# A change to a kernel

A Trainium2 kernel in Tile. Each change is traced through the code before it is run; then its result is given, and at the end why.

## The inputs

From the reference program:

~~~python
D_MODEL = 1024
BATCH = 1
SEQ = 2048
DEPTH = 1
D_MIX = D_MODEL
ATTN_WIDTH = D_MIX // 2
SSM_WIDTH = D_MIX - ATTN_WIDTH
QK_NOPE_DIM = 128
QK_ROPE_DIM = 64
V_HEAD_DIM = 128
N_ATTN_HEADS = ATTN_WIDTH // V_HEAD_DIM
Q_RANK = D_MODEL // 4
KV_RANK = D_MODEL // 8
ROPE_THETA = 10000.0
Q_BLOCK = 128
SSM_GROUP_CH = 16
SSM_GROUPS = SSM_WIDTH // SSM_GROUP_CH
SSM_STATE = 64
DT_MIN = 1e-3
DT_MAX = 1e-1
EPS = 1e-6
SPLITS = (Q_RANK, KV_RANK, QK_ROPE_DIM, ATTN_WIDTH, SSM_WIDTH, SSM_WIDTH)
D_IN = sum(SPLITS)
kernel_name = "hymba_mla_s5_sandwich_encoder"
_drawn_inputs = setup_inputs
def setup_inputs(seed: int = 0) -> dict:
    key = jax.random.key(seed)
    ks = jax.random.split(key, 24)
    f32 = jnp.float32
    L, G, P, H = DEPTH, SSM_GROUPS, SSM_STATE, SSM_GROUP_CH
    def nrm(k, shape, std):
        return jax.random.normal(k, shape, f32) * std
    def gain(k, n):
        return 1.0 + 0.05 * jax.random.normal(k, (L, n), f32)
    x = jax.random.normal(ks[0], (BATCH, SEQ, D_MODEL), f32)
    inc = jax.random.randint(ks[1], (BATCH, SEQ), 1, 3, dtype=jnp.int32)
    positions = jnp.cumsum(inc, axis=1, dtype=jnp.int32) - 1
    n_idx = jnp.arange(P, dtype=f32)
    lam_re = -0.5 + 0.01 * jax.random.normal(ks[2], (L, 2, G, P), f32)
    lam_im = math.pi * n_idx + 0.01 * jax.random.normal(ks[3], (L, 2, G, P), f32)
    log_dt = jax.random.uniform(ks[4], (L, 2, G), f32, math.log(DT_MIN), math.log(DT_MAX))
    return {
        "x": x,
        "positions": positions,
        "pre_norm_g": gain(ks[5], D_MODEL),
        "w_in": nrm(ks[6], (L, D_MODEL, D_IN), D_MODEL ** -0.5),
        "q_norm_g": gain(ks[7], Q_RANK),
        "w_uq": nrm(ks[8], (L, Q_RANK, N_ATTN_HEADS * (QK_NOPE_DIM + QK_ROPE_DIM)), Q_RANK ** -0.5),
        "kv_norm_g": gain(ks[9], KV_RANK),
        "w_ukv": nrm(ks[10], (L, KV_RANK, N_ATTN_HEADS * (QK_NOPE_DIM + V_HEAD_DIM)), KV_RANK ** -0.5),
        "attn_out_g": gain(ks[11], ATTN_WIDTH),
        "s5_lam_re": lam_re,
        "s5_lam_im": lam_im,
        "s5_log_dt": log_dt,
        "s5_b_re": nrm(ks[12], (L, 2, G, P, H), (2.0 * H) ** -0.5),
        "s5_b_im": nrm(ks[13], (L, 2, G, P, H), (2.0 * H) ** -0.5),
        "s5_c_re": nrm(ks[14], (L, 2, G, H, P), (2.0 * P) ** -0.5),
        "s5_c_im": nrm(ks[15], (L, 2, G, H, P), (2.0 * P) ** -0.5),
        "s5_d": nrm(ks[16], (L, SSM_WIDTH), 1.0),
        "w_glu": nrm(ks[17], (L, SSM_WIDTH, SSM_WIDTH), SSM_WIDTH ** -0.5),
        "b_glu": nrm(ks[18], (L, SSM_WIDTH), 0.02),
        "ssm_out_g": gain(ks[19], SSM_WIDTH),
        "w_out": nrm(ks[20], (L, D_MIX, D_MODEL), D_MIX ** -0.5),
        "post_norm_g": gain(ks[21], D_MODEL),
    }
def setup_inputs(seed=0):
    import zlib
    import numpy as np
    out = dict(_drawn_inputs(seed))
    spreads = {}
    factors = {'s5_lam_re': 200.0,
     'b_glu': 8.0,
     'ssm_out_g': 9.221,
     'q_norm_g': 4.24,
     'attn_out_g': 4.163,
     's5_log_dt': 22.216,
     's5_b_re': 29.328,
     's5_b_im': 29.008,
     's5_c_re': 29.104,
     's5_c_im': 29.056,
     's5_lam_im': 8.0}
    for name, (base, spread) in spreads.items():
        noise = np.random.default_rng([zlib.crc32(name.encode()), seed]).standard_normal(out[name].shape)
        drawn = base * np.exp(spread * noise) if base else spread * noise
        out[name] = __import__('jax').numpy.asarray(drawn.astype(out[name].dtype))
    for name, factor in factors.items():
        out[name] = (out[name] * factor).astype(out[name].dtype)
    return out
~~~

## The kernel

This version passes the check below. Parts that the changes do not touch are left out, as marked.

~~~python
import math
from contextlib import ExitStack
import numpy as np
import concourse.bass as bass
import concourse.tile as tile
from concourse import mybir
from concourse.masks import make_identity
from concourse._compat import with_exitstack
F32 = mybir.dt.float32
F32R = mybir.dt.float32r
BF16 = mybir.dt.bfloat16
I32 = mybir.dt.int32
AF = mybir.ActivationFunctionType
ALU = mybir.AluOpType
AX = mybir.AxisListType
PSUM = bass.MemoryType.PSUM
DRAM = bass.MemoryType.DRAM
P = 128
SEQ = 2048
DM = 1024
KD = DM // P
NT = SEQ // P
NH = 4
QR = 256
ROPE = 64
HALF = ROPE // 2
NZ = 448
NG = 32
GH = 16
T = 16
EPS = 1e-6
SCALE = (128 + 64) ** -0.5
MAGIC = 1.5 * 2.0 ** 23
TWO_PI = 2.0 * math.pi
# ... lines 35 to 40 left out
GELU_C = math.sqrt(2.0 / math.pi)
GELU_A = 0.044715
BUDGET = 1560
MANUAL = {mybir.EngineType.PE, mybir.EngineType.Activation, mybir.EngineType.DVE, mybir.EngineType.Pool, mybir.EngineType.SP}
def f32(a):
    return a.bitcast(F32)
class Metered:
    def __init__(self, eng):
        self.eng, self.n = eng, 0
    def __getattr__(self, name):
        f = getattr(self.eng, name)
        def call(out, *a, **k):
            self.n += 60 + math.prod(out.shape[1:])
            return f(out, *a, **k)
        return call
class Scratch:
    def __init__(self, pool, shape, tag):
        self.pool, self.shape, self.tag = pool, list(shape), tag
    def __call__(self):
        n = math.prod(self.shape[1:])
        t = self.pool.tile([P, 32 if n <= 32 else 512], F32, tag=self.tag, name=self.tag)[:, :n]
        return t.rearrange("p (a b) -> p a b", b=self.shape[2]) if len(self.shape) == 3 else t
def reduce_angle(eng, sc, out, ang):
    k = sc()
    eng.tensor_scalar(k, ang, 1.0 / TWO_PI, MAGIC, ALU.mult, ALU.add)
    eng.tensor_scalar(k, k, MAGIC, None, ALU.subtract)
    yield
    eng.scalar_tensor_tensor(out, k, -PI_1, ang, ALU.mult, ALU.add)
    for c in (PI_2, PI_3, PI_4):
        yield
        eng.scalar_tensor_tensor(out, k, -c, out, ALU.mult, ALU.add)
    yield
def sincos(eng, sc, sin_out, cos_out, r):
# ... lines 74 to 80 left out
    yield
    s2 = sc()
    eng.scalar_tensor_tensor(s2, a, 1.0, r, ALU.add, ALU.mult)
    c = [(-1.0) ** n / math.factorial(2 * n) for n in range(1, 8)]
    eng.tensor_scalar(a, z, c[6], None, ALU.mult)
# ... lines 86 to 88 left out
    yield
    eng.scalar_tensor_tensor(sin_out, a, 1.0, s2, ALU.add, ALU.mult)
    yield
    eng.scalar_tensor_tensor(cos_out, s2, -0.5, s2, ALU.mult, ALU.mult)
    eng.tensor_scalar(cos_out, cos_out, 1.0, None, ALU.add)
    yield
def exp_of(eng, sc, pool, out, x):
# ... lines 96 to 107 left out
    e = pool.tile(sc.shape, I32, tag="expi", name="expi")
# ... lines 109 to 112 left out
def bc(ap, dims):
    return ap.to_broadcast(dims)
@with_exitstack
def tile_hymba(ctx, tc, x, pos, inv_freq, pre_g, w_in, q_g, w_uqT, w_uqr, kv_g, w_ukT, w_uv, attn_g,
# ... lines 117 to 120 left out
    V, A, G, PE, SP = nc.vector, nc.scalar, nc.gpsimd, nc.tensor, nc.sync
    xv = x.rearrange("(c s) d -> s c d", s=NT)
    ov = out.rearrange("(c s) d -> s c d", s=NT)
    dram = ctx.enter_context(tc.tile_pool(name="dram", bufs=1, space=DRAM))
    con = ctx.enter_context(tc.tile_pool(name="con", bufs=1))
    sm = ctx.enter_context(tc.tile_pool(name="sm", bufs=4))
    u_d = dram.tile([P, NT, 512], F32, tag="u_d", name="u_d")
    g_d = dram.tile([NT, P, 1024], F32, tag="g_d", name="g_d")
    z_d = dram.tile([NT, P, NZ], F32, tag="z_d", name="z_d")
    o_d = dram.tile([NT, P, 512], F32, tag="o_d", name="o_d")
    y_d = dram.tile([P, NT, 512], F32, tag="y_d", name="y_d")
    k_d = dram.tile([NG, GH, 33, GH], F32, tag="k_d", name="k_d")
    ident = con.tile([P, P], F32, tag="ident", name="ident")
    make_identity(nc, ident)
    nhalf = con.tile([P, 2], F32, tag="nhalf", name="nhalf")
    G.memset(nhalf, -0.5)
    kvg = con.tile([P, 1], F32, tag="kvg", name="kvg")
    kvgs = con.tile([P, 1], F32, tag="kvgs", name="kvgs")
    qg = con.tile([P, 2], F32, tag="qg", name="qg")
    qgs = con.tile([P, 2], F32, tag="qgs", name="qgs")
    preg = con.tile([P, KD], F32, tag="preg", name="preg")
    SP.dma_start(preg, pre_g)
    def small_consts():
        SP.dma_start(kvg, kv_g)
        V.tensor_scalar(kvgs, kvg, SCALE, None, ALU.mult)
        SP.dma_start(qg, q_g)
        V.tensor_scalar(qgs, qg, SCALE, None, ALU.mult)
    def rsqrt_of(ss, n, scale, eps=EPS):
        v = sm.tile([P, n], F32, tag=f"rv{n}", name="rv")
        r = sm.tile([P, n], F32, tag=f"rr{n}", name="rr")
        V.tensor_scalar(v, ss, scale, eps, ALU.mult, ALU.add)
        G.tensor_tensor(r, v, nhalf[:, :n], ALU.pow)
        return r
    def split(hi, lo, src, scale=None):
        if scale is None:
            A.activation(hi, src, AF.Copy)
            V.tensor_tensor(lo, src, f32(hi), ALU.subtract)
        else:
            A.activation(hi, src, AF.Copy, scale=scale)
            V.scalar_tensor_tensor(lo, src, scale, f32(hi), ALU.mult, ALU.subtract)
    def mm3(ps, ahi, alo, bhi, blo, first, last):
        PE.matmul(ps, ahi, bhi, start=first, stop=False)
        PE.matmul(ps, ahi, blo, start=False, stop=False)
        PE.matmul(ps, alo, bhi, start=False, stop=last)
    midp = ctx.enter_context(tc.tile_pool(name="mid", bufs=1, side="right"))
    ropec = midp.tile([P, NT, HALF], F32, tag="ropec", name="ropec")
    ropes = midp.tile([P, NT, 2, HALF], F32, tag="ropes", name="ropes")
# ... lines 168 to 173 left out
    tab_d = dram.tile([P, NG // 4, 4 * n_tab], F32, tag="tab_d", name="tab_d")
    def cmul3(eng2, out_ap, a1, b1, a2, b2, dims, tmp):
        V.tensor_tensor(out_ap, a1, b1, ALU.mult)
        eng2.tensor_tensor(tmp, a2, b2, ALU.mult)
        V.tensor_tensor(out_ap, out_ap, tmp, ALU.add)
    def build(vt, tmp, q_r, q_i, c1, c2, eng2):
        d = [P, 2, T, GH]
        v4 = vt.rearrange("p a (s h) -> p a s h", h=GH)
        t4 = tmp.rearrange("p a (s h) -> p a s h", h=GH)
        def q4(q):
            return bc(q.unsqueeze(1).unsqueeze(3), d)
        def c4(c):
            return bc(c.unsqueeze(2), d)
        cmul3(eng2, v4, q4(q_r), c4(c1), q4(q_i), c4(c2), d, t4)
    ph1, ph1a, ph1b, ph1g = ExitStack(), ExitStack(), ExitStack(), ExitStack()
    def pool(st, name, bufs, **kw):
        return st.enter_context(tc.tile_pool(name=name, bufs=bufs, reuse_waits="tile", **kw))
# ... lines 191 to 203 left out
    BLK = [("z", 0, NZ), ("u", 960, 512), ("ga", 448, 512), ("gs", 1472, 512)]
    wh, wl = {}, {}
    def load_raw(nm, c0, n, k):
        ring, tag = (stg, "st") if k % 4 == 3 else (s5t, "sc")
        raw = ring.tile([P, 512], F32, tag=tag, name=f"raw_{nm}{k}")
        SP.dma_start(raw[:, :n], w_in[k * P:(k + 1) * P, c0:c0 + n])
        return raw
    def split_w(nm, n, k, raw):
        if nm not in wh:
            wh[nm] = wp[nm].tile([P, KD, n], F32R, tag=f"wh_{nm}", name=f"wh_{nm}")
            wl[nm] = wp[nm].tile([P, KD, n], F32R, tag=f"wl_{nm}", name=f"wl_{nm}")
        split(wh[nm][:, k, :], wl[nm][:, k, :], raw[:, :n], preg[:, k:k + 1])
    def load_w(nm, c0, n, ks=range(KD)):
        for k in ks:
            split_w(nm, n, k, load_raw(nm, c0, n, k))
    def load_x(s):
        xt = xp.tile([P, DM], F32, tag="xt", name=f"xt{s}")
        SP.dma_start(xt, xv[s])
        return xt
    def norm_x(xt):
        junk = jp.tile([P, DM], BF16, tag="junk", name="junk")
        ss = sm.tile([P, 1], F32, tag="ss", name="ss")
        A.activation(junk, xt, AF.Square, accum_out=ss)
        r = rsqrt_of(ss, 1, 1.0 / DM)
        V.tensor_scalar(xt, xt, r, None, ALU.mult)
    def turn(xt):
        hh = hp.tile([P, KD, P], F32R, tag="hh", name="hh")
        hl = hp.tile([P, KD, P], F32R, tag="hl", name="hl")
        pts = []
        for j in range(2):
            pt = psT.tile([P, 4, P], F32, tag="pt", name="pt")
            for k in range(4):
                PE.transpose(pt[:, k, :], xt[:, (4 * j + k) * P:(4 * j + k + 1) * P], ident)
            pts.append(pt)
        for j in range(2):
            split(hh[:, 4 * j:4 * j + 4, :], hl[:, 4 * j:4 * j + 4, :], pts[j])
        return hh, hl
    def gemm(nm, n, hh, hl):
        ps = psZ.tile([P, 512], F32, tag="z", name=f"z_{nm}")
        for k in range(KD):
            mm3(ps[:, :n], hh[:, k, :], hl[:, k, :], wh[nm][:, k, :], wl[nm][:, k, :], k == 0, k == KD - 1)
        return ps
    def do_z(s, hh, hl):
        ps = gemm("z", NZ, hh, hl)
        z = stg.tile([P, 512], F32, tag="st", name="zst")
        A.activation(z[:, :NZ], ps[:, :NZ], AF.Copy)
        junk = jp.tile([P, DM], BF16, tag="junk", name="junk")
        ss = sm.tile([P, 2], F32, tag="ss2", name="ss2")
        A.activation(junk[:, :256], z[:, 0:256], AF.Square, accum_out=ss[:, 0:1])
        A.activation(junk[:, 256:384], z[:, 256:384], AF.Square, accum_out=ss[:, 1:2])
        v = sm.tile([P, 2], F32, tag="rv2", name="rv")
        r = sm.tile([P, 2], F32, tag="rr2", name="rr")
# ... lines 256 to 261 left out
    def do_u(s, hh, hl):
        ps = gemm("u", 512, hh, hl)
        st = stg.tile([P, 512], F32, tag="st", name="ust")
        A.activation(st, ps, AF.Copy)
        A.dma_start(u_d[:, s, :], st)
    def do_gate(s, nm, c, hh, hl):
        ps = gemm(nm, 512, hh, hl)
        t = stg.tile([P, 512], F32, tag="tt", name="tt", bufs=2)
        A.activation(t, ps, AF.Tanh, scale=0.5)
        st = stg.tile([P, 512], F32, tag="st", name="gst")
        V.scalar_tensor_tensor(st, t, 1.0, ps, ALU.add, ALU.mult)
        G.dma_start(g_d[s, :, c:c + 512], st)
    VM = Metered(V)
    def rope_tables():
        pi = s5p.tile([P, NT], I32, tag="pi", name="pi")
        pf = s5p.tile([P, NT], F32, tag="pf", name="pf")
        SP.dma_start(pi, pos)
        V.tensor_copy(pf, pi)
        inv = s5p.tile([P, HALF], F32, tag="inv", name="inv")
# ... lines 281 to 288 left out
    def s5_params():
        e = VM
        sc = Scratch(s5t, [P, NG], "scs")
        def new(tag, m=1):
            return s5p.tile([P, NG] + ([m] if m > 1 else []), F32, tag=tag, name=tag)
        def store(nm, ap):
            o, m = F[nm]
            G.dma_start(tab_d[:, :, o:o + 4 * m], ap.rearrange("p (q g) m -> p q (g m)", g=4))
        def neg(src, m):
            t_ = Scratch(s5t, [P, NG, m], "sc")()
            e.tensor_scalar(t_, src, -1.0, None, ALU.mult)
            return t_
# ... lines 301 to 303 left out
        for d in range(2):
            SP.dma_start(ld[64 * d:64 * d + 64, :], bc(log_dt[d:d + 1, :], [64, NG]))
        e.tensor_scalar(lr, lr, -1e-4, None, ALU.min)
        dt, a, b, r1, rT = new("dt"), new("pa"), new("pb"), new("r1"), new("rT")
# ... lines 308 to 347 left out
        while n < T:
            d = [P, NG, n]
            pr, pi_ = bc(wr[:, :, n:n + 1], d), bc(wi[:, :, n:n + 1], d)
            sr, si = wr[:, :, 1:n + 1], wi[:, :, 1:n + 1]
# ... lines 352 to 361 left out
            yield
        sg = Scratch(s5t, [P, NG, GH], "sc")
        for nm, w in (("qr", wr), ("qi", wi)):
            q = sg()
# ... lines 366 to 374 left out
        idx = s5p.tile([P, 16], F32, tag="idx", name="idx")
        G.iota(idx, [[1, 16]], base=0, channel_multiplier=0, allow_small_or_imprecise_dtypes=True)
        ep_r, ep_i = new("epr"), new("epi")
        for nm, src, m in (("b", phi, 16), ("a", ph16, 8)):
            d3 = [P, NG, m]
            sp = Scratch(s5t, d3, "sc")
            hi, lo = new("hi" + nm), new("lo" + nm)
# ... lines 382 to 398 left out
            if nm == "b":
                store("bs", so)
                store("bc", co)
            else:
                store("aa3", so)
                store("aa2", co)
# ... lines 405 to 407 left out
        br, bi = new("br", GH), new("bi", GH)
        d = [P, NG, GH]
        def cm(orr, oi, ar, ai, xr_, xi_):
            ar, ai = bc(ar.unsqueeze(2), d), bc(ai.unsqueeze(2), d)
# ... lines 412 to 442 left out
        pc = psK.tile([P, 512], F32, tag="k", name="pc")
        rawn = neg(rawi, GH)
        yield from wait_steps(1)
        for g in range(NG):
            o = pc[0:GH, g * GH:(g + 1) * GH]
            PE.matmul(o, br[:, g, :], rawr[:, g, :], start=True, stop=False)
            PE.matmul(o, bi[:, g, :], rawn[:, g, :], start=False, stop=True)
        dsk = s5p.tile([GH, NG], F32, tag="dsk", name="dsk")
        SP.dma_start(dsk, s5_d)
        yield from wait_steps(2)
        cst = sg()
        d16 = [GH, NG, GH]
        e.tensor_tensor(cst[0:GH], bc(dsk.unsqueeze(2), d16), bc(ident[0:GH, 0:GH].unsqueeze(1), d16), ALU.mult)
        e.tensor_tensor(cst[0:GH], cst[0:GH], pc[0:GH, :].rearrange("p (g h) -> p g h", g=NG), ALU.add)
        G.dma_start(k_d[:, :, 16, :].rearrange("g i h -> i g h"), cst[0:GH])
        yield
# ... lines 459 to 464 left out
    def tables():
        yield from rope_tables()
        yield from s5_params()
    gen = tables()
    def wait_steps(n):
        for _ in range(n):
            VM.n += BUDGET
            yield
    def step():
        VM.n -= BUDGET
        while VM.n < 0 and next(gen, "end") != "end":
            pass
    def blocks(ss, hs):
        for f in (lambda s, h: do_z(s, *h), lambda s, h: do_u(s, *h),
                  lambda s, h: do_gate(s, "ga", 0, *h), lambda s, h: do_gate(s, "gs", 512, *h)):
            for s, h in zip(ss, hs):
                f(s, h)
                yield
    def absorbed():
        uq = [s5t.tile([P, 512], F32, tag="sc", name=f"uqT{j}") for j in range(2)]
        ukT = s5t.tile([P, 512], F32, tag="sc", name="ukT")
# ... lines 486 to 490 left out
        for k in range(2):
            pw = psZ.tile([P, 512], F32, tag="z", name="pw")
# ... lines 493 to 497 left out
        raw = stg.tile([P, 2, 256], F32, tag="st", name="rawq")
# ... lines 499 to 513 left out
    for s in range(0, NT, 2):
        last = s + 2 == NT
        nxt = []
        blk = blocks((s, s + 1), hs)
        for n in range(4 if last else 8):
            next(blk)
            if s == 0 and n == 0:
                hs.append(turn(xs[1]))
                load_w(*BLK[1])
                small_consts()
            if not last and n == 0:
                xs = [load_x(s + 2), load_x(s + 3)]
            if s == 0 and n in (1, 3):
                load_w(*BLK[2 + n // 2])
            if not last and n in (1, 2):
                norm_x(xs[n - 1])
            if n >= 6:
# ... lines 531 to 538 left out
    kT_h = kp.tile([P, SEQ], F32R, tag="kT_h", name="kT_h")
    kT_l = kp.tile([P, SEQ], F32R, tag="kT_l", name="kT_l")
    kn_h = kp.tile([P, NT, P], F32R, tag="kn_h", name="kn_h")
    kn_l = kp.tile([P, NT, P], F32R, tag="kn_l", name="kn_l")
    krS = kp.tile([P, SEQ], F32R, tag="krS", name="krS")
    wuv = kp.tile([P, 512], F32, tag="wuv", name="wuv")
    def keys(q):
        t4 = slice(4 * q, 4 * q + 4)
        c = slice(q * 512, q * 512 + 512)
        zk = stg.tile([P, 4, P], F32, tag="st", name="zk")
        zr = stg.tile([P, 4, 2, HALF], F32, tag="st", name="zr")
# ... lines 550 to 552 left out
        kr2 = stg.tile([P, 4, 2, ROPE], F32, tag="st", name="kr2")
        kab = stg.tile([P, 2, 4, 2, HALF], F32, tag="tt", name="kab", bufs=2)
# ... lines 555 to 561 left out
        pt = psT.tile([P, 512], F32, tag="pt", name="ptk")
        pr = psZ.tile([P, 512], F32, tag="z", name="ptr")
# ... lines 564 to 572 left out
    def qprep(b, ps_pool, tg):
        qo = [None] * NH
        zq = qt_p.tile([P, 2, QR], F32, tag="zq", name="zq")
        SP.dma_start(zq, z_d[2 * b:2 * b + 2, :, 0:QR].rearrange("s c d -> c s d"))
        yield
        pt = ps_pool.tile([P, 512], F32, tag=tg, name="ptq")
        for k in range(2):
            for t in range(2):
                PE.transpose(pt[:, k * 256 + t * P:k * 256 + (t + 1) * P], zq[:, t, k * P:(k + 1) * P], ident)
        zh = qt_p.tile([P, 2, 256], F32R, tag="zh", name="zh")
        zl = qt_p.tile([P, 2, 256], F32R, tag="zl", name="zl")
        zhf, zlf = (z.rearrange("p a b -> p (a b)") for z in (zh, zl))
        A.activation(zhf, pt, AF.Copy)
        yield
        V.tensor_tensor(zlf, pt, f32(zhf), ALU.subtract)
        yield
        qd = []
        def nope(h):
            qo[h] = qp.tile([P, 4, 256], F32R, tag="qo", name=f"qo{b}_{h}")
            ps = ps_pool.tile([P, 512], F32, tag=tg, name="psq")[:, 0:256]
            w = slice(h * P, (h + 1) * P)
            for k in range(2):
                mm3(ps, wab_h[:, k, w], wab_l[:, k, w], zh[:, k, :], zl[:, k, :], k == 0, k == 1)
            A.activation(qo[h][:, 0, :], ps, AF.Copy, scale=kvgs)
            yield
            V.scalar_tensor_tensor(qo[h][:, 1, :], ps, kvgs, f32(qo[h][:, 0, :]), ALU.mult, ALU.subtract)
            yield
        def rope(t):
            s = 2 * b + t
            ps = ps_pool.tile([P, 512], F32, tag=tg, name="psr")
            w = slice(t * P, (t + 1) * P)
            for k in range(2):
                mm3(ps[:, 0:256], zh[:, k, w], zl[:, k, w], wqr_h[:, k, :], wqr_l[:, k, :], k == 0, k == 1)
            yield
            pv = ps[:, 0:256].rearrange("p (h a b) -> p h a b", h=NH, a=2)
            d = [P, NH, 2, HALF]
            ta = qt_p.tile(d, F32, tag="ta", name="ta")
            tb = qt_p.tile(d, F32, tag="tb", name="tb")
            V.tensor_tensor(ta, pv, bc(ropec[:, s, :].unsqueeze(1).unsqueeze(1), d), ALU.mult)
            V.tensor_tensor(tb, pv[:, :, ::-1, :], bc(ropes[:, s, :, :].unsqueeze(1), d), ALU.mult)
            q2 = qt_p.tile([P, NH, 2, ROPE], F32, tag="qd", name="qd", bufs=2)
            d2 = [P, NH, 2, ROPE]
            G.tensor_tensor(q2, bc(ta.rearrange("p h a b -> p h (a b)").unsqueeze(2), d2),
                            bc(tb.rearrange("p h a b -> p h (a b)").unsqueeze(2), d2), ALU.add)
            qd.append(q2)
            yield
        def rope_turn(t):
            pt = ps_pool.tile([P, NH, P], F32, tag=tg, name="ptr2")
            for h in range(NH):
                PE.transpose(pt[:, h, :], qd[t][:, h].rearrange("p a b -> p (a b)"), ident)
            w = slice(t * P, (t + 1) * P)
            for h in range(NH):
                A.activation(qo[h][:, 2, w], pt[:, h, :], AF.Copy)
            yield
            for h in range(NH):
                V.tensor_tensor(qo[h][:, 3, w], pt[:, h, :], f32(qo[h][:, 2, w]), ALU.subtract)
            yield
        for p_ in (nope(0), nope(1), rope(0), rope(1), nope(2), nope(3), rope_turn(0), rope_turn(1)):
            yield from p_
        return qo
    def both(*gens):
        out, live = [None] * len(gens), list(range(len(gens)))
        while live:
            for i in list(live):
                try:
                    next(gens[i])
                except StopIteration as e:
                    out[i] = e.value
                    live.remove(i)
        return out
    def run(g, n):
        for _ in range(n):
            next(g)
# ... lines 646 to 660 left out
    qp = pool(ph2, "qp", 6)
    ep = pool(ph2, "ep", 13)
    pp = pool(ph2, "pp", 2)
    op = pool(ph2, "op", 2)
    qt_p = pool(ph2q, "qt", 1)
    wab_h = qt_p.tile([P, 2, 512], F32R, tag="wab_h", name="wab_h")
    wab_l = qt_p.tile([P, 2, 512], F32R, tag="wab_l", name="wab_l")
    wqr_h = qt_p.tile([P, 2, 256], F32R, tag="wqr_h", name="wqr_h")
    wqr_l = qt_p.tile([P, 2, 256], F32R, tag="wqr_l", name="wqr_l")
    run(ab, 1)
    q0 = qprep(0, psZ, "z")
    next(q0)
    next(blk)
    run(ks[1], 1)
    run(ks[2], 1)
    run(ks[3], 1)
    V.tensor_scalar(wuv, wuv, kvg, None, ALU.mult)
    run(ab, 1)
    run(q0, 1)
    next(blk)
    run(q0, 1)
    run(ks[2], 1)
    run(ks[3], 1)
    run(q0, 2)
    run(q0, 2)
    run(q0, 2)
    run(ks[3], 1)
    qo0 = []
    def q0run():
        qo0.append((yield from q0))
    both(q0run())
    ph1.close()
    s1 = pool(s5x, "s1", 1, side="right")
    s2 = pool(s5x, "s2", 1, side="right")
    psS = pool(ph2, "psS", 2, space=PSUM)
    psP = pool(ph2, "psP", 2, space=PSUM)
    psA = pool(ph2, "psA", 1, space=PSUM)
    psQ = pool(ph2, "psQ", 1, space=PSUM)
    psM = pool(ph2, "psM", 2, space=PSUM)
    Gt = [s1.tile([P, 258], F32, tag=f"G{i}", name=f"G{i}") for i in range(2)]
    Xm = [s1.tile([P, 2, P], F32, tag=f"X{i}", name=f"X{i}") for i in range(2)]
    Bm = [s1.tile([P, 4, 2, 32], F32, tag=f"Bm{i}", name=f"Bm{i}") for i in range(2)]
    for t_ in Gt + Xm + Bm:
        G.memset(t_, 0.0)
    mask01 = s1.tile([P, 2, P], F32, tag="mask01", name="mask01")
    G.memset(mask01, 1.0)
    G.memset(mask01[0:64, :, P - 1:P], 0.0)
    G.memset(mask01[64:P, :, 0:1], 0.0)
    S5 = {}
    def s5_load(q):
        tb = s1.tile([P, 4 * n_tab], F32, tag="tab", name=f"tab{q}", bufs=2)
        SP.dma_start(tb, tab_d[:, q, :])
        def fld(nm, n=1):
            o, m = F[nm]
            ap = tb[:, o:o + 4 * m * n]
            return ap.rearrange("p (r g m) -> p g r m", r=n, g=4) if n > 1 else ap.rearrange("p (g m) -> p g m", g=4)
        f = dict(qr=fld("qr"), qi=fld("qi"), bt=fld("bt0", 3), bb=fld("br", 2), ct=fld("ct0", 3), aa=fld("aa0", 4),
                 bc=fld("bc"), bs=fld("bs"), rt=fld("rt"), v=[])
        f["u"] = s1.tile([P, NT, 64], F32, tag="u4", name=f"u4_{q}", bufs=2)
        SP.dma_start(f["u"], u_d[:, :, q * 64:(q + 1) * 64])
        S5[q] = f
    def ops4(tile_, q_r, q_i, c1, c2):
        d = [P, 2, T, GH]
        def q4(q):
            return bc(q.unsqueeze(1).unsqueeze(3), d)
        def c4(c):
            return bc(c.unsqueeze(2), d)
        return tile_.rearrange("p a (s h) -> p a s h", h=GH), q4(q_r), c4(c1), q4(q_i), c4(c2)
    def two(tile_, tmp, *o):
        t4, q1, c1, q2, c2 = ops4(tile_, *o)
        V.tensor_tensor(t4, q1, c1, ALU.mult)
        G.tensor_tensor(ops4(tmp, *o)[0], q2, c2, ALU.mult)
    def v_build(q, i):
        f = S5[q]
        vt = s2.tile([P, 2, 256], F32, tag="v", name="v", bufs=5)
        tmp = s2.tile([P, 2, 256], F32, tag="tmp", name="tmp", bufs=2)
        two(vt, tmp, f["qr"][:, i, :], f["qi"][:, i, :], f["ct"][:, i, 0:2, :], f["ct"][:, i, 1:3, :])
        f["v"].append(vt)
        yield
        V.tensor_tensor(vt, vt, tmp, ALU.add)
    def k_build(q):
        f = S5[q]
        bm = Bm[q % 2]
        G.tensor_copy(bm[0:64, :, :, 0:GH], f["bb"][0:64])
        G.tensor_copy(bm[64:P, :, :, GH:32], f["bb"][64:P])
        yield
        pk = psM.tile([P, 512], F32, tag="m", name="pk")
        for i in range(4):
            for ri in range(2):
                PE.matmul(pk[32 * i:32 * i + 32, 0:256], bm[:, i, ri, :], f["v"][i][:, ri, :],
                          start=ri == 0, stop=ri == 1, tile_position=(0, 32 * i))
        ks = s2.tile([P, 256], F32, tag="ks", name="ks")
        A.activation(ks, pk[:, 0:256], AF.Copy)
        yield
        for i in range(4):
            g = 4 * q + i
            SP.dma_start(k_d[g, :, 17:33, :], ks[32 * i:32 * i + GH, :])
            SP.dma_start(k_d[g, :, 0:16, :], ks[32 * i + GH:32 * i + 32, :])
        m3 = s1.tile([P, 4, 384], F32, tag="m3", name="m3", bufs=2)
        kv = k_d[4 * q:4 * q + 4].rearrange("g i l h -> i g (l h)")
        for s8 in range(8):
            SP.dma_start(m3[s8 * GH:(s8 + 1) * GH, :, :], kv[:, :, (8 - s8) * GH:(8 - s8) * GH + 384])
        f["m3"] = m3
    def group(g):
        q, i = divmod(g, 4)
        f = S5[q]
        hs = slice(i * GH, (i + 1) * GH)
        ug = s2.tile([P, T, GH], F32, tag="ug", name="ug")
        G.tensor_copy(ug, f["u"][:, :, hs])
        wt = s2.tile([P, 2, 256], F32, tag="w", name="w")
        tmp = s2.tile([P, 2, 256], F32, tag="tmp", name="tmp", bufs=2)
        two(wt, tmp, f["qr"][:, i, ::-1], f["qi"][:, i, ::-1], f["bt"][:, i, 1:3, :], f["bt"][:, i, 0:2, :])
        yield "pre"
        yield "post"
        V.tensor_tensor(wt, wt, tmp, ALU.add)
        t3 = s2.tile([P, 3, 8, 16], F32, tag="t3", name="t3")
        t3b = s2.tile([P, 3, 8, 16], F32, tag="t3b", name="t3b")
        d = [P, 3, 8, 16]
        def b4(t):
            return bc(t[:, i, :].unsqueeze(1).unsqueeze(1), d)
        G.tensor_tensor(t3, bc(f["aa"][:, i, 1:4, :].unsqueeze(3), d), b4(f["bc"]), ALU.mult)
        G.tensor_tensor(t3b, bc(f["aa"][:, i, 0:3, :].unsqueeze(3), d), b4(f["bs"]), ALU.mult)
        yield "pre"
        pu = psM.tile([P, 512], F32, tag="m", name="pu")
        ugf = ug.rearrange("p s h -> p (s h)")
        for a in range(2):
            PE.transpose(pu[:, a * P:(a + 1) * P], ugf[:, a * P:(a + 1) * P], ident)
        ut = s2.tile([P, 256], F32, tag="ut", name="ut", bufs=2)
        A.activation(ut, pu[:, 0:256], AF.Copy)
        yield "post"
        G.tensor_tensor(t3, t3, t3b, ALU.add)
        t3 = t3.rearrange("p a b c -> p a (b c)")
        yield "pre"
        pw = psM.tile([P, 512], F32, tag="m", name="pw2")
        for ri in range(2):
            for a in range(2):
                j = ri * 2 + a
                PE.transpose(pw[:, j * P:(j + 1) * P], wt[:, ri, a * P:(a + 1) * P], ident)
        wT = s2.tile([P, 512], F32, tag="wT", name="wT")
        A.activation(wT, pw, AF.Copy)
        yield "post"
        yield "pre"
        px = psM.tile([P, 512], F32, tag="m", name="px")
        for ri in range(2):
            for a in range(2):
                j = ri * 2 + a
                PE.matmul(px[:, ri * P:(ri + 1) * P], wT[:, j * P:(j + 1) * P], ut[:, a * P:(a + 1) * P],
                          start=a == 0, stop=a == 1)
        yield "post"
        x3 = px[:, 0:256].rearrange("p (a c) -> p a c", a=2)
        d = [P, 2, P]
        co, si = bc(t3[:, 1:2, :], d), t3[:, ::-2, :]
        ta = s2.tile(d, F32, tag="ta", name="ta")
        tb = s2.tile(d, F32, tag="tb", name="tb")
        V.tensor_tensor(ta, x3, co, ALU.mult)
        V.tensor_tensor(tb, x3[:, ::-1, :], si, ALU.mult)
        d0 = s2.tile(d, F32, tag="d0", name="d0")
        A.activation(d0, mask01, AF.Copy, scale=f["rt"][:, i, :])
        yield "pre"
        yield "post"
        xm, gt = Xm[g % 2], Gt[g % 2]
        V.tensor_tensor(xm[0:64, :, 0:P - 1], ta[0:64, :, 0:P - 1], tb[0:64, :, 0:P - 1], ALU.add)
        V.tensor_tensor(xm[64:P, :, 1:P], ta[64:P, :, 1:P], tb[64:P, :, 1:P], ALU.add)
        yield "pre"
        yield "post"
        xf = xm.rearrange("p a c -> p (a c)")
        df = d0.rearrange("p a c -> p (a c)")
        V.tensor_tensor_scan(gt[0:64, 2:258], df[0:64, :], xf[0:64, :], 0.0, ALU.mult, ALU.add)
        V.tensor_tensor_scan(gt[64:P, 0:256][:, ::-1], df[64:P, ::-1], xf[64:P, ::-1], 0.0, ALU.mult, ALU.add)
        yield "pre"
        yield "post"
        g3 = gt[:, 1:257].rearrange("p (a c) -> p a c", a=2)
        hc = s2.tile(d, F32, tag="hc", name="hc")
        tb2 = s2.tile(d, F32, tag="tb2", name="tb2")
        V.tensor_tensor(hc, g3, co, ALU.mult)
        V.tensor_tensor(tb2, g3[:, ::-1, :], si, ALU.mult)
        V.tensor_tensor(hc, hc, tb2, ALU.subtract)
        yield "pre"
        yield "post"
        yield "pre"
        py = psM.tile([P, 512], F32, tag="m", name="py")
        m, vt = f["m3"][:, i, :], f["v"][i]
        PE.matmul(py[:, 0:256], ut[:, 0:P], m[:, 128:384], start=True, stop=False)
        PE.matmul(py[:, 0:256], ut[:, P:256], m[:, 0:256], start=False, stop=False)
        PE.matmul(py[:, 0:256], hc[:, 0, :], vt[:, 0, :], start=False, stop=False)
        PE.matmul(py[:, 0:256], hc[:, 1, :], vt[:, 1, :], start=False, stop=True)
        if i == 0:
            f["y"] = s1.tile([P, NT, 64], F32, tag="y4", name=f"y4_{q}")
        A.activation(f["y"][:, :, hs], py[:, 0:256].rearrange("p (s h) -> p s h", h=GH), AF.Copy)
        if i == 3:
            SP.dma_start(y_d[:, :, q * 64:(q + 1) * 64], f["y"])
        yield "end"
    PERIOD, S5_0 = 7, 6
    live, extra = [], []
    def s5_pre(t):
        if t == -1:
            s5_load(0)
        if 0 <= t < 4:
            extra.append(v_build(0, t))
        if t == 4:
            extra.append(k_build(0))
        g, o = divmod(t - S5_0, PERIOD)
        if 0 <= g < NG:
            q, i = divmod(g, 4)
            if o == 0:
                live.append(group(g))
                if i == 0 and q < 7:
                    s5_load(q + 1)
            if q < 7 and o == 2:
                extra.append(v_build(q + 1, i))
            if q < 7 and i == 3 and o == 4:
                extra.append(k_build(q + 1))
        for x_ in list(extra):
            if next(x_, "end") == "end":
                extra.remove(x_)
        for x_ in live:
            next(x_)
    def s5_post(t):
        for x_ in list(live):
            if next(x_) == "end":
                live.remove(x_)
    def scores(qo, st, i):
        qt, kb = i % 2, i // 2
        w = slice(qt * P, (qt + 1) * P)
        c = slice(kb * 512, (kb + 1) * 512)
        ps = psS.tile([P, 512], F32, tag="s", name="sc")
        PE.matmul(ps, qo[:, 0, w], kT_h[:, c], start=True, stop=False)
        PE.matmul(ps, qo[:, 0, w], kT_l[:, c], start=False, stop=False)
        PE.matmul(ps, qo[:, 1, w], kT_h[:, c], start=False, stop=False)
        PE.matmul(ps, qo[:, 2, w], krS[:, c], start=False, stop=False)
        PE.matmul(ps, qo[:, 3, w], krS[:, c], start=False, stop=True)
        V.tensor_reduce(st["nm"][:, qt, kb:kb + 1], ps, AX.X, ALU.max, negate=True)
        st["s"] = ps
    def expo(st, i):
        qt, kb = i % 2, i // 2
        e = ep.tile([P, 512], F32, tag="e", name="e")
        A.activation(e, st.pop("s"), AF.Exp, bias=st["nm"][:, qt, kb:kb + 1], accum_out=st["L"][:, qt, kb:kb + 1])
        st["e"][qt, kb] = e
    def stats(st):
        nm, L = st["nm"], st["L"]
        d = [P, 2, 4]
        m = sm.tile([P, 2], F32, tag="m", name="m")
        V.tensor_reduce(m, nm, AX.X, ALU.min)
        f = sm.tile(d, F32, tag="f", name="f")
        V.tensor_tensor(f, bc(m.unsqueeze(2), d), nm, ALU.subtract)
        A.activation(f, f, AF.Exp)
        st["f"] = f
        yield
        V.tensor_tensor(L, L, f, ALU.mult)
        t = sm.tile([P, 2], F32, tag="lt", name="lt")
        V.tensor_reduce(t, L, AX.X, ALU.add)
        V.reciprocal(t, t)
        V.tensor_tensor(f, f, bc(t.unsqueeze(2), d), ALU.mult)
        yield
    def norm(st, i):
        qt, kb = i % 2, i // 2
        e = st["e"][qt, kb]
        A.activation(e, e, AF.Copy, scale=st["f"][:, qt, kb:kb + 1])
    def transp(st, j):
        pt = psP.tile([P, 2, 2, P], F32, tag="p", name="pt2")
        for kk in range(2):
            kt = 2 * j + kk
            for qt in range(2):
                o = (kt % 4) * P
                PE.transpose(pt[:, kk, qt, :], st["e"][qt, kt // 4][:, o:o + P], ident)
        hi = pp.tile([P, 512], F32R, tag="phi", name="phi")
        lo = pp.tile([P, 512], F32R, tag="plo", name="plo")
        ptf = pt.rearrange("p a b c -> p (a b c)")
        A.activation(hi, ptf, AF.Copy)
        st["p"][j] = hi, lo
        return lo, ptf, hi
    def av(st, j):
        if j == 0:
            st["av"] = psA.tile([P, 256], F32, tag="av", name="av")
        hi, lo = st["p"].pop(j)
        for kk in range(2):
            kt = 2 * j + kk
            w = slice(kk * 256, (kk + 1) * 256)
            o = st["av"]
            PE.matmul(o, kn_h[:, kt, :], hi[:, w], start=kt == 0, stop=False)
            PE.matmul(o, kn_l[:, kt, :], hi[:, w], start=False, stop=False)
            PE.matmul(o, kn_h[:, kt, :], lo[:, w], start=False, stop=kt == NT - 1)
        if j == 7:
            st["avs"] = op.tile([P, 256], F32, tag="avs", name="avs")
            A.activation(st["avs"], st["av"], AF.Copy)
    def unit_out(b, h, st):
        a = st["avs"]
        ps = psQ.tile([P, 512], F32, tag="q", name="po")
        for qt in range(2):
            PE.matmul(ps[:, qt * P:(qt + 1) * P], a[:, qt * P:(qt + 1) * P], wuv[:, h * P:(h + 1) * P], start=True, stop=True)
        o = op.tile([P, 2, P], F32, tag="o", name="o")
        A.activation(o, ps[:, 0:256].rearrange("p (a b) -> p a b", a=2), AF.Copy)
        SP.dma_start(o_d[2 * b:2 * b + 2, :, h * P:(h + 1) * P].rearrange("s c d -> c s d"), o)
    wo_h, wo_l, W3 = {}, {}, {}
    NEARLY = 7
    LD = 5
    def wout(pool, raws, k):
        wo_h[k] = pool.tile([P, DM], F32R, tag=f"woh{k}", name=f"woh{k}")
        wo_l[k] = pool.tile([P, DM], F32R, tag=f"wol{k}", name=f"wol{k}")
        raw = raws.tile([P, DM], F32, tag="raw", name="raw")
        SP.dma_start(raw, w_out[k * P:(k + 1) * P, :])
        split(wo_h[k], wo_l[k], raw, W3["ga"][:, k:k + 1])
    def out_weights():
        wp3 = ctx.enter_context(tc.tile_pool(name="wp3", bufs=1, side="right", reuse_waits="tile"))
        rawp = ctx.enter_context(tc.tile_pool(name="rawp", bufs=2, side="right", reuse_waits="tile"))
        ga = wp3.tile([P, KD], F32, tag="ga", name="ga")
        SP.dma_start(ga[:, 0:4], attn_g)
        SP.dma_start(ga[:, 4:8], ssm_g)
        V.tensor_scalar(ga[:, 0:4], ga[:, 0:4], 0.5, None, ALU.mult)
        V.tensor_scalar(ga[:, 4:8], ga[:, 4:8], 0.125, None, ALU.mult)
        halfc = wp3.tile([P, 1], F32, tag="halfc", name="halfc")
        G.memset(halfc, 0.5)
        bglu = wp3.tile([P, 512], F32, tag="bglu", name="bglu")
        SP.dma_start(bglu, bc(b_glu, [P, 512]))
        postg = wp3.tile([P, DM], F32, tag="postg", name="postg")
        SP.dma_start(postg, bc(post_g, [P, DM]))
        wg_h = wp3.tile([P, 4, 512], F32R, tag="wg_h", name="wg_h")
        wg_l = wp3.tile([P, 4, 512], F32R, tag="wg_l", name="wg_l")
        W3.update(ga=ga, bglu=bglu, postg=postg, wg_h=wg_h, wg_l=wg_l, rawp=rawp)
        for k in range(4):
            raw = rawp.tile([P, DM], F32, tag="raw", name="raw")
            SP.dma_start(raw[:, 0:512], w_glu[k * P:(k + 1) * P, :])
            split(wg_h[:, k, :], wg_l[:, k, :], raw[:, 0:512], halfc)
            yield
        for k in range(NEARLY):
            wout(wp3, rawp, k)
            yield
    units = [(b, h) for b in range(8) for h in range(NH)]
    NU = len(units)
    qo = {0: qo0[0]}
    sts = {}
    late, qb, qdone = None, None, None
    NLAG, LAG, AVLAG = 9, 11, 1
    QSTEPS = {0, 1, 2, 5, 6, 7, 8, 9, 10, 13, 14, 17, 18, 21, 22, 23, 24, 25, 26, 27}
    s5_pre(-1)
    for t in range(8 * NU + LAG + AVLAG + 2):
        n, i = divmod(t, 8)
        if n >= 1 and i == 0 and n - 1 < NU:
            run(sts[n - 1]["stats"], 1)
        m, j = divmod(t - NLAG, 8)
        if 0 <= m < NU:
            norm(sts[m], j)
        s5_pre(t)
        if n < NU:
            b, h = units[n]
            if i == 0:
                sts[n] = dict(e={}, p={}, nm=sm.tile([P, 2, 4], F32, tag="nm", name="nm"),
                              L=sm.tile([P, 2, 4], F32, tag="L", name="L"))
            scores(qo[b][h], sts[n], i)
        m, j = divmod(t - LAG, 8)
        lo = transp(sts[m], j) if 0 <= m < NU else None
        if n < NU:
            expo(sts[n], i)
            if i == 7:
                sts[n]["stats"] = stats(sts[n])
                run(sts[n]["stats"], 1)
        if lo is not None:
            V.tensor_tensor(lo[0], lo[1], f32(lo[2]), ALU.subtract)
        m, j = divmod(t - LAG - AVLAG, 8)
        if 0 <= m < NU:
            av(sts[m], j)
        m, j = divmod(t - LAG - AVLAG - 1, 8)
        if 0 <= m < NU and j == 7:
            unit_out(*units[m], sts.pop(m))
        s5_post(t)
        if n < NU and b + 1 < 8:
            k = 8 * h + i
            if k == 0:
                qb = qprep(b + 1, psQ, "q")
            if k in QSTEPS:
                try:
                    next(qb)
                except StopIteration as e_:
                    qo[b + 1] = e_.value
                    qb = None
        if n < NU and h == NH - 1 and i == 7:
            assert b == 7 or b + 1 in qo
            qo.pop(b)
        if late is None and t >= S5_0 + PERIOD * NG + 3 and b == 7:
            s5x.close()
            ph2q.close()
            late = out_weights()
        if late is not None and i % 2 == 1:
            next(late, None)
    for _ in late:
        pass
    ph2.close()
    wp4 = ctx.enter_context(tc.tile_pool(name="wp4", bufs=1, reuse_waits="tile"))
    ld = ctx.enter_context(tc.tile_pool(name="ld", bufs=LD, reuse_waits="tile"))
    tp = ctx.enter_context(tc.tile_pool(name="tp", bufs=2, reuse_waits="tile"))
    ps3 = ctx.enter_context(tc.tile_pool(name="ps3", bufs=4, space=PSUM, reuse_waits="tile"))
    psO = ctx.enter_context(tc.tile_pool(name="psO", bufs=2, space=PSUM, reuse_waits="tile"))
    bglu, postg, wg_h, wg_l = (W3[n] for n in ("bglu", "postg", "wg_h", "wg_l"))
    for k in range(NEARLY, KD):
        wout(wp4, W3["rawp"], k)
    def turned(src, n, tag):
        pts = []
        for j in range(n // 4):
            pt = ps3.tile([P, 4, P], F32, tag="t", name="t")
            for i in range(4):
                PE.transpose(pt[:, i, :], src[:, (4 * j + i) * P:(4 * j + i + 1) * P], ident)
            pts.append(pt)
        hi = tp.tile([P, n, P], F32R, tag=tag + "h", name=tag + "h")
        lo = tp.tile([P, n, P], F32R, tag=tag + "l", name=tag + "l")
        for j, pt in enumerate(pts):
            split(hi[:, 4 * j:4 * j + 4, :], lo[:, 4 * j:4 * j + 4, :], pt)
        return hi, lo
    def load(s):
        m = dict(s=s)
        for nm, n, src in (("y", 512, y_d[:, s, :]), ("o", 512, o_d[s]), ("g", DM, g_d[s]), ("x", DM, xv[s])):
            m[nm] = ld.tile([P, n], F32, tag=nm, name=nm)
            SP.dma_start(m[nm], src)
        return m
    def gelu(m):
        y = m["y"]
        t = tp.tile([P, 512], F32, tag="t", name="t")
        A.activation(t, y, AF.Square)
        V.tensor_scalar(t, t, GELU_A, 1.0, ALU.mult, ALU.add)
        V.tensor_tensor(t, t, y, ALU.mult)
        A.activation(t, t, AF.Tanh, scale=GELU_C)
        yield
        V.scalar_tensor_tensor(y, t, 1.0, y, ALU.add, ALU.mult)
        yield
    def glu(m):
        pg = ps3.tile([P, 512], F32, tag="t", name="pg")
        for k in range(4):
            mm3(pg, m["yh"][:, k, :], m["yl"][:, k, :], wg_h[:, k, :], wg_l[:, k, :], k == 0, k == 3)
        m["pg"] = pg
    def glu2(m):
        y, o, g = m["y"], m["o"], m["g"]
        ss = sm.tile([P, 2], F32, tag="ss2", name="ss2")
        v = tp.tile([P, 512], F32, tag="v", name="v")
        j = tp.tile([P, 512], BF16, tag="jk", name="jk")
        A.activation(j, o, AF.Square, accum_out=ss[:, 0:1])
        V.tensor_tensor(v, m["pg"], bglu, ALU.add)
        A.activation(v, v, AF.Tanh, scale=0.5)
        yield
        V.scalar_tensor_tensor(y, v, 1.0, y, ALU.add, ALU.mult)
        j2 = tp.tile([P, 512], BF16, tag="jk", name="jk2")
        A.activation(j2, y, AF.Square, scale=0.25, accum_out=ss[:, 1:2])
        yield
        r = rsqrt_of(ss, 2, 1.0 / 512)
        V.scalar_tensor_tensor(g[:, 0:512], o, r[:, 0:1], g[:, 0:512], ALU.mult, ALU.mult)
        V.scalar_tensor_tensor(g[:, 512:1024], y, r[:, 1:2], g[:, 512:1024], ALU.mult, ALU.mult)
        yield
    def wout_mm(m, j):
        if j == 0:
            m["po"] = psO.tile([P, DM], F32, tag="o", name="po")
        c = slice(j * 512, (j + 1) * 512)
        for k in range(KD):
            mm3(m["po"][:, c], m["ah"][:, k, :], m["al"][:, k, :], wo_h[k][:, c], wo_l[k][:, c], k == 0, k == KD - 1)
    def post(m):
        sq = tp.tile([P, DM], BF16, tag="sq", name="sq", bufs=1)
        s_ = sm.tile([P, 1], F32, tag="ss", name="ss")
        A.activation(sq, m["po"], AF.Square, accum_out=s_)
        r = rsqrt_of(s_, 1, 1.0 / DM)
        yield
        res = tp.tile([P, DM], F32, tag="res", name="res")
        V.scalar_tensor_tensor(res, m["po"], r, postg, ALU.mult, ALU.mult)
        yield
        V.tensor_tensor(res, res, m["x"], ALU.add)
        SP.dma_start(ov[m["s"]], res)
        yield
    def stage(g):
        if g is not None:
            next(g)
    ms = {0: load(0), 1: load(1)}
    for n in range(NT + 3):
        m0, m1, m2, m3_ = (ms.get(n - k) if 0 <= n - k < NT else None for k in range(4))
        if m1:
            glu(m1)
        p_ = post(m3_) if m3_ else None
        g0 = gelu(m0) if m0 else None
        g1 = glu2(m1) if m1 else None
        stage(p_)
        stage(g0)
# ... lines 1137 to 1153 left out
_OUTS = [((SEQ, DM), "float32")]
def layout(i):
# ... lines 1156 to 1159 left out
    return {
# ... lines 1161 to 1171 left out
        "attn_g": c(i["attn_out_g"][0].reshape(4, P).T),
        "lam_re": c(i["s5_lam_re"][0].transpose(0, 2, 1).reshape(P, NG)),
        "lam_im": c(i["s5_lam_im"][0].transpose(0, 2, 1).reshape(P, NG)),
        "log_dt": c(i["s5_log_dt"][0]),
        "b_re": c(i["s5_b_re"][0].transpose(0, 2, 1, 3).reshape(P, NG, GH)),
        "b_im": c(i["s5_b_im"][0].transpose(0, 2, 1, 3).reshape(P, NG, GH)),
        "c_re": c(i["s5_c_re"][0].transpose(0, 3, 1, 2).reshape(P, NG, GH)),
        "c_im": c(i["s5_c_im"][0].transpose(0, 3, 1, 2).reshape(P, NG, GH)),
        "s5_d": c(i["s5_d"][0].reshape(NG, GH).T),
        "w_glu": c(i["w_glu"][0]),
        "b_glu": c(i["b_glu"][0].reshape(1, 512)),
# ... lines 1183 to 1186 left out
def build(nc, arrays, dbg=None):
    args = [nc.dram_tensor(f"in_{k}_dram", a.shape, mybir.dt.from_np(a.dtype), kind="ExternalInput").ap()
            for k, a in arrays.items()]
    outs = [nc.dram_tensor(f"out_{i}_dram", shape, mybir.dt.from_np(np.dtype(dtype)), kind="ExternalOutput").ap()
            for i, (shape, dtype) in enumerate(_OUTS)]
    with tile.TileContext(nc) as tc:
        tile_hymba(tc, *args, *outs, dbg=dbg)
def kernel(**inputs):
    import concourse.bacc as _bacc
    from concourse.bass_utils import run_bass_kernel_spmd as _run
    arrays = layout({k: np.asarray(v) for k, v in inputs.items()})
    nc = _bacc.Bacc("TRN2", target_bir_lowering=False, num_devices=1)
    build(nc, arrays)
    r = _run(nc, [{f"in_{k}_dram": a for k, a in arrays.items()}], core_ids=[0])
    return r.results[0]["out_0_dram"].reshape(1, SEQ, DM)
~~~

## The check

Each version is built for the chip and then run in the instruction-level simulator with its race detector on. The run must end, and the outputs must be finite and agree with the reference within bounds. A version can fail by a data race, a semaphore race, a deadlock, NaN or inf, wrong values, a read of memory that it has not written, or a refusal by the build. The simulator fills memory that was never written with NaN and refuses most reads of bytes that still belong to an earlier tile. Tile gives a tile its slot at its first write; tiles of one tag take their slots in the order in which the code first writes them, while other ready work may be reordered; a deadlock over slots is found when the kernel is built.

## Change 1, to the kernel above

~~~diff
--- before.py
+++ after.py
@@ -737,7 +737,7 @@
         two(vt, tmp, f["qr"][:, i, :], f["qi"][:, i, :], f["ct"][:, i, 0:2, :], f["ct"][:, i, 1:3, :])
         f["v"].append(vt)
         yield
-        V.tensor_tensor(vt, vt, tmp, ALU.add)
+        G.tensor_tensor(vt, vt, tmp, ALU.add)
     def k_build(q):
         f = S5[q]
         bm = Bm[q % 2]
@@ -772,8 +772,10 @@
         two(wt, tmp, f["qr"][:, i, ::-1], f["qi"][:, i, ::-1], f["bt"][:, i, 1:3, :], f["bt"][:, i, 0:2, :])
         yield "pre"
         yield "post"
-        V.tensor_tensor(wt, wt, tmp, ALU.add)
-        t3 = s2.tile([P, 3, 8, 16], F32, tag="t3", name="t3")
+        G.tensor_tensor(wt, wt, tmp, ALU.add)
+        yield "pre"
+        yield "post"
+        t3 = s2.tile([P, 3, 8, 16], F32, tag="t3", name="t3", bufs=2)
         t3b = s2.tile([P, 3, 8, 16], F32, tag="t3b", name="t3b")
         d = [P, 3, 8, 16]
         def b4(t):
@@ -823,6 +825,8 @@
         V.tensor_tensor(xm[64:P, :, 1:P], ta[64:P, :, 1:P], tb[64:P, :, 1:P], ALU.add)
         yield "pre"
         yield "post"
+        yield "pre"
+        yield "post"
         xf = xm.rearrange("p a c -> p (a c)")
         df = d0.rearrange("p a c -> p (a c)")
         V.tensor_tensor_scan(gt[0:64, 2:258], df[0:64, :], xf[0:64, :], 0.0, ALU.mult, ALU.add)
@@ -834,6 +838,8 @@
         tb2 = s2.tile(d, F32, tag="tb2", name="tb2")
         V.tensor_tensor(hc, g3, co, ALU.mult)
         V.tensor_tensor(tb2, g3[:, ::-1, :], si, ALU.mult)
+        yield "pre"
+        yield "post"
         V.tensor_tensor(hc, hc, tb2, ALU.subtract)
         yield "pre"
         yield "post"
@@ -866,9 +872,9 @@
                 live.append(group(g))
                 if i == 0 and q < 7:
                     s5_load(q + 1)
-            if q < 7 and o == 2:
+            if q < 7 and o == 3:
                 extra.append(v_build(q + 1, i))
-            if q < 7 and i == 3 and o == 4:
+            if q < 7 and i == 3 and o == 5:
                 extra.append(k_build(q + 1))
         for x_ in list(extra):
             if next(x_, "end") == "end":
@@ -991,7 +997,7 @@
     sts = {}
     late, qb, qdone = None, None, None
     NLAG, LAG, AVLAG = 9, 11, 1
-    QSTEPS = {0, 1, 2, 5, 6, 7, 8, 9, 10, 13, 14, 17, 18, 21, 22, 23, 24, 25, 26, 27}
+    QOFF = {0, 1, 4, 5, 6}
     s5_pre(-1)
     for t in range(8 * NU + LAG + AVLAG + 2):
         n, i = divmod(t, 8)
@@ -1027,7 +1033,7 @@
             k = 8 * h + i
             if k == 0:
                 qb = qprep(b + 1, psQ, "q")
-            if k in QSTEPS:
+            if qb and (t - S5_0) % PERIOD in QOFF:
                 try:
                     next(qb)
                 except StopIteration as e_:
@@ -1036,7 +1042,7 @@
         if n < NU and h == NH - 1 and i == 7:
             assert b == 7 or b + 1 in qo
             qo.pop(b)
-        if late is None and t >= S5_0 + PERIOD * NG + 3 and b == 7:
+        if late is None and t >= S5_0 + PERIOD * NG + 5 and b == 7:
             s5x.close()
             ph2q.close()
             late = out_weights()
~~~

### Trace

1. The diff, hunk by hunk.
- `v_build`: the add into `vt` moves from V to G (tags `v`, bufs 5, and `tmp`, bufs 2).
- `group`, first part: the `wt` add moves to G, one "pre"/"post" pair is added after it, and `t3` gets bufs=2.
- `group`, after `xm`: one added pair before the scans.
- `group`, after the `hc`/`tb2` products: one added pair before the subtraction.
- `s5_pre`: `v_build(q + 1, i)` starts at o == 3 instead of 2, `k_build` at 5 instead of 4.
- `QSTEPS` is replaced by `QOFF = {0, 1, 4, 5, 6}`, tested against `(t - S5_0) % PERIOD` (psum tag `q`, bufs 1).
- The `late` threshold goes from +3 to +5.

2. Legality of the moved adds. `vt`, `wt` and `tmp` are SBUF fp32 tiles of [P, 2, 256]. The Trainium skill's GPSIMD page bars that engine from PSUM, and no PSUM operand appears here. `tmp` is written by G in `two`, `vt` by V; both exist under those names before the add. Each Q7 core reads only its own 16 partitions, so no cross-core read arises, and the V-to-G edge is a tracked tile dependency. Legal, and the sum is the same.

3. Stage table of `group`, before the change: 0 `two`; 1 add, `t3`, post `pu`; 2 post `pw`; 3 post `px`; 4 `ta`/`tb`/`d0`; 5 `xm`; 6 scans; 7 `hc`; 8 post `py`, "end". After it: 0 `two`; 1 add; 2 `t3`, post `pu`; 3 post `pw`; 4 post `px`; 5 `ta`/`tb`/`d0`; 6 `xm`; 7 empty; 8 scans; 9 products; 10 subtraction; 11 post `py`, "end". The pairs still alternate, so `s5_post` meets "end" on a post call. With PERIOD 7, stages 7 to 11 of group g-1 coincide with o = 0 to 4 of group g. Two groups at most are live.

4. Do the bufs=1 tags survive the longer life? `ug` is read last at stage 2, `w` at 3, `wT` at 4, `ta`/`tb` at 6, `d0` at 8; each is written again seven ticks after its first write. `d0`: written at 5, next at 12. `hc`: written at 9, read at 11, next at 16. `ut`, bufs 2: written at 2, read to 11; the reuse is at 16. `t3`: read to stage 9, and two slots reach 16. `Xm[g % 2]` and `Gt[g % 2]` return after 14 ticks. All close.

5. `v`, bufs=5. Tile number n = 4(q+1)+i is first written by `two(vt, ...)` in `v_build(q + 1, i)`, and takes the slot of n-5 = 4q+i-1, the tile of group g-1. Its last reader is `PE.matmul(py[:, 0:256], hc[:, 1, :], vt[:, 1, :], ...)`. Before the change that ran at stage 8, o = 1 post, and the new write came at o = 2: reader first. After it the reader is at stage 11, o = 4 post, and the new write at o = 3. The writer is now ahead of the last reader in program order.

6. First trip by numbers. Group 0 starts at t = 6 and group 1 at t = 13. `v_build(1, 0)` runs at t = 9 and takes the fifth slot, still free. `v_build(1, 1)` runs at t = 16 as tile 5 and needs tile 0's slot. Group 0's `py` is at t = 6+11 = 17 post. At t = 16 the extras run before `live`, so V's stream holds the write of tile 5, then group 0's stage 10, `V.tensor_tensor(hc, hc, tb2, ALU.subtract)`. The same pattern repeats for later groups with q < 7, g = 12 included.

7. Does this close a cycle? Tile 5's first V write waits for the release of tile 0, which waits for `py` of group 0. `py` waits for `hc`, finished by V's subtraction. If V keeps program order, the subtraction stands behind the write: a cycle on V and PE. If ready work may pass the blocked write, the subtraction needs only `hc` and `tb2`; `py` also needs `ut`, `m3`, old `vt` and a psM slot, none resting on tile 5. The data edges alone form no cycle.

8. Which order holds? `MANUAL` names all five engines and its use is in lines left out, so the scheduler's freedom is not shown by a printed line. The printed lines do show slot counts fitted to program order: `ep` has 13 slots for an `e` tile written at tick i and read through `transp` at most 12 ticks later; `v` had its reader at o = 1 post and the next write at o = 2; `QSTEPS` kept ticks 4, 12, 20 and 28 out of each held psQ pair. The question stays open, with weight toward engines in written order.

9. `k_build` after the shift: the last `v` add is at o = 4, Bm copies at 5, `pk` at 6, DMAs and `m3` at 7, which is o = 0 of the next group. Group 4(q+1) reads `m3` at its stage 11. `f["v"]` holds four tiles by then. The initial builds at t = 0 to 6 are unchanged.

10. `QOFF` count. `qprep` has 3+8+4+4 = 19 yields, so 20 calls end it. Any 28 consecutive ticks hold 20 active ones, so it ends by k = 27 and the assertion `b + 1 in qo` holds. The earliest 14th call, first write of the fourth new `qo`, is at k = 17, after head 1's scores end at 15.

11. psQ, bufs 1: `unit_out` runs where t % 8 == 4. In block 0, calls 14 and 15 fall at t = 19 and 20, with `po` at t = 20 between `psq` and its V read. V's read there needs nothing issued on PE after `po`, so this instance closes even in order. Since `QOFF` skips two ticks of seven, a held pair may straddle a skip in another block; that hazard has the same nature as step 7.

12. End of the phase: group 31 starts at 6+217 = 223 and ends at 234. The threshold is 6+224+5 = 235, in unit 29, b = 7. The `y_d` store is issued before `s5x.close()`. The remaining `late` steps drain in `for _ in late`. Extra space is one `t3` slot, 3*8*16*4 = 1536 bytes; a total cannot be formed.

13. Weighing. Values, indices, operands and the end of the phase close. The remaining fault is the `v` ring: bufs 5 no longer covers a `py` moved three ticks later while `v_build` moved one, and the blocked V write stands before the subtraction that `py` needs. It is a deadlock if V is issued as written, and only a stall if ready work passes it. The slot arithmetic of the passing code tips the forecast to a slot deadlock at build, with a substantial chance of a pass.

Verdict before the run: it deadlocks (chance of passing: 40 in 100).

### Result

The version deadlocked.

~~~text
DeadlockException: Deadlock detected!
Tile v_3898 (needed by I-3900, InstTensorTensor from kernel.py::731) is waiting for a slot of tag 'v' (without tag= or offset=, a tile's tag is its name) of pool 's2' (bufs=5); all of that tag's slots are held by v_3477, v_3495, v_3509, v_3523, v_3673.
If the tiles on a line above must be live at the same time, raise bufs= for their tag or give some of them another tag.
  line 1205, in kernel: build(nc, arrays)
  line 1198, in build: with tile.TileContext(nc) as tc:
~~~

## Trying a fix

Steps 5 and 6: v_3898 is tile 5; v_3477 is tile 0, unreleased until group 0's `py`. The build opening at o == 5 follows that read. Step 11's straddle is real too: `psq` written at t = 35, read at 38, `po` at 36; likewise 203, 206, 204. Held reads must follow immediately.

~~~diff
--- before.py
+++ after.py
@@ -873,7 +873,7 @@
                 if i == 0 and q < 7:
                     s5_load(q + 1)
-            if q < 7 and o == 3:
+            if q < 7 and o == 5:
                 extra.append(v_build(q + 1, i))
-            if q < 7 and i == 3 and o == 5:
+            if q < 7 and i == 3 and o == 6:
                 extra.append(k_build(q + 1))
         for x_ in list(extra):
@@ -1033,6 +1033,7 @@
             k = 8 * h + i
             if k == 0:
-                qb = qprep(b + 1, psQ, "q")
-            if qb and (t - S5_0) % PERIOD in QOFF:
+                qb, qn = qprep(b + 1, psQ, "q"), 0
+            if qb and ((t - S5_0) % PERIOD in QOFF or (qn > 0 and qn % 2 == 0)):
+                qn += 1
                 try:
                     next(qb)
~~~

The new `v` write at o = 5 follows `py` at o = 4, with no slot added. The last add is at o = 6, `pk` one tick later and `m3` well before its reader. Each psQ read now comes one tick after its write, so `po` never stands before a later tick's scores. The 14th `qprep` call comes no earlier than k = 15, after head 1's scores. The extra `t3` slot's space and omitted lines remain the risk. Chance of passing: 86 in 100.

The patched version passed the check.

The run confirms that the two hunks together build and agree with the reference; the patched version was not run on a chip. The `psQ` hunk was not tested alone, so its deadlock is unproven. The tile held from t = 203 to 206 is the `psr` of `rope(1)`, written by the tenth call, and not a `psq`. "must follow immediately" is too strong: a read in `po`'s tick is safe. `po` always precedes a later tick's scores; a held read no longer follows both. The patch cures the fault, giving up the start at `o == 3` and some of `QOFF`'s gaps.

## Why change 1 failed

A tile waits until a slot of its tag is released, by the check's rule and the message; on an engine that keeps written order, a blocked write also holds whatever stands behind it. No printed line shows that V keeps written order here. The deadlock bears it out, since the data edges alone form no cycle. Before the change `py` ran at stage 8, one tick before the new write.

For `psQ` the rule is the same: with one slot, a held pair may not have `po` and a later tick's `scores` between its write and its V read. `QSTEPS` had kept that order.

On a chip. The build stops while the instructions are being ordered, so no program exists and nothing reaches a chip.

The trace in hindsight. Steps 5 and 6 decided it, and they hold. The result bears out the in-order reading of steps 7 and 8: V did not pass its blocked write. Step 8 could only weigh the printed slot counts, since the use of `MANUAL` is in lines left out.

Step 11 left a second hazard open. At t = 32 to 35 `QOFF` makes four calls, and the fourth leaves `psq` held over t = 36 and 37, both skipped. V's read then stands behind the t = 37 `tensor_reduce`, which needs PE work after `po`. A further deadlock was likely, but no run tested it alone. The patched version makes the call after a held write whatever the offset, so the read comes before `po` or in its tick.

Step 12 is wrong that `late` steps remain for `for _ in late`. The ticks 235 to 269 hold 18 odd ones, and 12 calls end `out_weights`, so it ends inside the loop. This did not bear on the result.

To carry over. When pipeline stages are added between a tile's first write and its last reader, recount that tag's slots in issue order: check that behind the first write of the tile reusing a slot, on that write's engine, stands neither the last reader of the old tile nor work which that reader needs, directly or through another engine. A last reader on another engine that needs nothing held up by the write only makes the write wait.
